# A change to a kernel

A Trainium2 kernel in raw Bass. Each change is traced through the code before it is run; then its result is given, and at the end why.

## The inputs

From the reference program:

~~~python
D_MODEL = 1024
BATCH = 1
SEQ = 512
DEPTH = 1
MEM_LEN = 256
EPS = 1e-6
SSD_HEADS = 16
SSD_HEAD_DIM = 64
SSD_WIDTH = SSD_HEADS * SSD_HEAD_DIM
SSD_GROUPS = 4
SSD_STATE = 128
CONV_WIDTH = 4
SSD_CHUNK = 128
CONV_CH = SSD_WIDTH + 2 * SSD_GROUPS * SSD_STATE
DA_HEADS = 8
DA_HEAD_DIM = 64
DA_V_DIM = 2 * DA_HEAD_DIM
DA_WIDTH = DA_HEADS * DA_V_DIM
Q_BLOCK = 128
NUM_BUCKETS = 32
MAX_DISTANCE = 128
IN_SIZES = (SSD_WIDTH, CONV_CH, SSD_HEADS, DA_WIDTH, DA_WIDTH, DA_WIDTH)
IN_WIDTH = SSD_WIDTH + CONV_CH + SSD_HEADS + 3 * DA_WIDTH
MIX_WIDTH = SSD_WIDTH + DA_WIDTH
CROSS_HEADS = 4
CROSS_HEAD_DIM = D_MODEL // CROSS_HEADS
D_FF = 2816
N_ATTN_HEADS = 8
HEAD_DIM = 64
ATTN_WIDTH = N_ATTN_HEADS * HEAD_DIM
CONV_GROUPS = 8
CONV_WIDTH_2 = 512
CONV_K = 3
D_FF_2 = 4 * D_MODEL
PLE_DIM = 256
SPLIT_SIZES = (ATTN_WIDTH, ATTN_WIDTH, ATTN_WIDTH, CONV_WIDTH_2, CONV_WIDTH_2, CONV_WIDTH_2, D_MODEL, D_MODEL)
D_IN = sum(SPLIT_SIZES)
_drawn_inputs = setup_inputs
def setup_inputs(seed=0):
    out = dict(first_inputs(seed))
    for name, value in second_inputs(seed + 1).items():
        if name != "x":
            out[name + "_2"] = value
    return out
def setup_inputs(seed=0):
    import zlib
    import numpy as np
    out = dict(_drawn_inputs(seed))
    spreads = {}
    factors = {'norm_ffn1_w': 3.701,
     'conv_b': 5.553,
     'd_skip': 5.176,
     'ssd_norm_w': 3.892,
     'subln_w': 4.89,
     'norm_cross_w': 8.0,
     'norm_mem_w': 8.0,
     'norm_ffn2_w': 6.735,
     'g_ple_2': 23.659}
    for name, (base, spread) in spreads.items():
        noise = np.random.default_rng([zlib.crc32(name.encode()), seed]).standard_normal(out[name].shape)
        drawn = base * np.exp(spread * noise) if base else spread * noise
        out[name] = __import__('jax').numpy.asarray(drawn.astype(out[name].dtype))
    for name, factor in factors.items():
        out[name] = (out[name] * factor).astype(out[name].dtype)
    return out
~~~

## The kernel

This version passes the check below. Parts that the changes do not touch are left out, as marked.

~~~python
from contextlib import ExitStack
import numpy as np
import concourse.bass as bass
from concourse import mybir
F32 = mybir.dt.float32
F32R = mybir.dt.float32r
ALU = mybir.AluOpType
ACT = mybir.ActivationFunctionType
AX_X = mybir.AxisListType.X
ds = bass.ds
P = 128
S = 512
# ... lines 13 to 15 left out
FF = 2816
FC = FF // P
ML = 256
MT = ML // P
UC = 8
UNIT = UC * P
# ... lines 22 to 60 left out
for _r, _n in enumerate(ROUNDS):
    ITEMS += [("pair", sum(ROUNDS[:_r]) + _i) for _i in range(_n)] + [("out", 8 * _r + _i) for _i in range(8)]
OP0, RAW0, OPS = {}, {}, []
for _item in ITEMS:
    OP0[_item], RAW0[_item] = len(OPS), len(RAW0) and RAW0[_last] + 2 - (_last[0] == "out")
    OPS += [(_item, _i) for _i in range(7 if _item[0] == "pair" else 2)]
    _last = _item
NOPS, NRAW = len(OPS), RAW0[_last] + 1
FFN2_UNIT = UNIT0["qk2"]
assert FFN2_UNIT % RING == 0 and NRAW % RING == 0 and NOPS % 2 == 0
RAW_TOTAL = UNITS + 2 * NRAW
def slot_shift(unit):
    return (1 if unit < FFN2_UNIT else 2) * NOPS // 2 % RING
def raw_turns(unit):
    return (1 if unit < FFN2_UNIT else 2) * NRAW // RING
def half_slot(f, op):
    return (f * NOPS + op) % HALVES
# ... lines 78 to 94 left out
def build(nc, wstream, xT, memT, pT, cols_d, rows_d, wdt_d, relb_d, consts_d, onehot_d, pen_d, out):
    ctx = ExitStack()
    with ctx:
        sems = {}
        def sem(name):
            if name not in sems:
                sems[name] = ctx.enter_context(nc.semaphore(name))
            return sems[name]
# ... lines 103 to 114 left out
        cursor = [(nc.sbuf_base + 63) // 64 * 64]
        def fixed(name, shape, dt=F32):
            t = nc.alloc_sbuf_tensor_at(name, [P] + shape, dt, offset=cursor[0])
            cursor[0] += (int(np.prod(shape)) * 4 + 63) // 64 * 64
            return t
        x = fixed("x", [DC, S])
        cols = fixed("cols", [NCOLS])
        wdt = fixed("wdt", [8, 16])
        wdt_hi = fixed("wdt_hi", [8, 16], F32R)
        cursor[0] = -(-cursor[0] // LINE) * LINE
        GX_HI, GX_LO = cursor[0], cursor[0] + DC * S * 4
        gx_hi = fixed("gx_hi", [DC, S], F32R)
        gx_lo = fixed("gx_lo", [DC, S], F32R)
        w_raw = fixed("w_raw", [RING, UNIT])
        w_hi = fixed("w_hi", [RING, UNIT], F32R)
        w_lo = fixed("w_lo", [RING, UNIT], F32R)
        consts = fixed("consts", [7 * P])
        rows = fixed("rows", [NROWS])
        rstd_row = fixed("rstd_row", [S])
        sumsq = fixed("sumsq", [S])
        square = fixed("square", [S])
        rfin_row = fixed("rfin_row", [S])
        wdt_lo = fixed("wdt_lo", [8, 16], F32R)
        m_root = fixed("m_root", [MT])
        m_rstd = fixed("m_rstd", [MT])
        xmin = fixed("xmin", [16])
        xsum = fixed("xsum", [16])
        xrec = fixed("xrec", [16])
        y_sq, y_root, y_rstd = xmin, xsum, xrec
        REGION = -(-cursor[0] // 512) * 512
        cursor[0] = REGION + 96 * 1024 + 64
        rstd_col = fixed("rstd_col", [TT])
        root_col = fixed("root_col", [2 * TT])
        eps_col = fixed("eps_col", [1])
        subln = fixed("subln", [1])
        fin = fixed("fin", [32])
        REGION_END = nc.sbuf_usable_end if not callable(nc.sbuf_usable_end) else nc.sbuf_usable_end()
        assert cursor[0] <= REGION_END
        def at(name, kb, shape, dt=F32):
            off = REGION + int(kb * 1024)
            size = int(np.prod(shape)) * 4
            assert off + size <= REGION_END, (name, off + size - REGION_END)
            return nc.alloc_sbuf_tensor_at(name, [P] + shape, dt, offset=off)
        ident, tri_le, ones, flip, neg_ge, neg_ones, tri_lt = (consts[:, i * P:(i + 1) * P] for i in range(7))
        def first(i):
            return isinstance(i, int) and i == 0
        def tile_of(buf, c):
            if isinstance(c, int):
                return buf[:, c, :]
            n = buf.shape[2]
            return buf[:, :, :].rearrange("p a b -> p (a b)")[:, ds(c * n, n)]
        def col(name, i):
            return cols[:, COLS[name] + i:COLS[name] + i + 1]
        def col_at(name, i):
            return cols[:, ds(COLS[name] + i, 1)]
        PHASE = 192
        t_hi = nc.alloc_sbuf_tensor_at("t_hi", [P, DC // 2, 7 * 256], F32R, offset=GX_HI + PHASE)
        t_lo = nc.alloc_sbuf_tensor_at("t_lo", [P, DC // 2, 7 * 256], F32R, offset=REGION + PHASE)
        w_sum = at("w_sum", 28.5, [4, HALF])
        t_raw = at("t_raw", 36.5, [2, 8 * 256])
        x_sq = at("x_sq", 52.5, [DC, S])
        ff_hi = at("ff_hi", 36.5, [8, S], F32R)
        ff_lo = at("ff_lo", 52.5, [8, S], F32R)
        ff_gate = at("ff_gate", 68.5, [S])
        ff_up = at("ff_up", 70.5, [S])
        ff_silu = at("ff_silu", 72.5, [S])
        ff_act = at("ff_act", 74.5, [S])
# ... lines 182 to 187 stand in the diff
        bc = at("bc", 16, [8, S])
        xs_tok = at("xs_tok", 32, [TT, D])
        xs_T = at("xs_T", 48, [8, S])
        conv_in = at("conv_in", 92.5, [S + 3])
        conv_acc = at("conv_acc", 88.5, [S])
        dt_pre = at("dt_pre", 70.5, [TT, SH])
        dt_T = at("dt_T", 64, [S])
        dt_exp = at("dt_exp", 70.75, [TT, SH])
        dt_ln = at("dt_ln", 71, [TT, SH])
        dt = at("dt", 71.25, [TT, SH])
        a_row = at("a_row", 71.5, [SH])
        la = at("la", 71.75, [TT, SH])
        cum = at("cum", 72, [TT, SH])
        ecum = at("ecum", 72.5, [TT, SH])
        to_end = at("to_end", 72.75, [TT, SH])
        e_end = at("e_end", 73, [TT, SH])
        c_dec = at("c_dec", 73.25, [TT, SH])
        cb_m = at("cb_m", 74.5, [2, P])
        b_tok = at("b_tok", 75.5, [2, P])
        decay = at("decay", 76.5, [2, GH, P])
        mix_m = at("mix_m", 80.5, [2, GH, P])
        seg = at("seg", 64, [2, GH, P])
        state = at("state", 84.5, [SG, GH, SHD])
        xdt = at("xdt", 88.5, [2, GH, SHD])
        xdte = at("xdte", 90.5, [2, GH, SHD])
        y_a = at("y_a", 92.5, [GH, SHD])
        y_b = at("y_b", 93.5, [GH, SHD])
        y_c = at("y_c", 94.5, [GH, SHD])
        ysq_tmp = at("ysq_tmp", 69, [GH * SHD])
        ys_hi = at("ys_hi", 16, [DC, S], F32R)
        ys_lo = at("ys_lo", 32, [DC, S], F32R)
        q_T = at("q_T", 48, [AH, S])
        k_T = at("k_T", 64, [AH, S])
        v_tok = at("v_tok", 80, [TT, D])
        NB = P * (1 + 2 + 3 + 4)
        def in_gx(name, kb, shape):
            assert kb * 1024 + int(np.prod(shape)) * 4 <= 2 * DC * S * 4
            return nc.alloc_sbuf_tensor_at(name, [P] + shape, F32, offset=GX_HI + int(kb * 1024))
        prob = in_gx("prob", 4, [2, 2, NB])
        w_T = in_gx("w_T", 24, [NB])
        o_sq = in_gx("o_sq", 29, [S])
        lam_tmp = in_gx("lam_tmp", 29, [SHD])
        rsum = in_gx("rsum", 31, [2, 8])
        rrec = in_gx("rrec", 31.125, [2, 8])
        amin = in_gx("amin", 31.25, [2, 8])
        o_root = in_gx("o_root", 31.5, [TT * AH])
        o_rstd = in_gx("o_rstd", 31.625, [TT * AH])
        lam = in_gx("lam", 31.75, [8])
        o_nrm = in_gx("o_nrm", 0, [2, S])
        o_un = at("o_un", 0, [AH, S])
        bias_h = [square, rfin_row]
        o_hi = at("o_hi", 48, [AH, S], F32R)
        o_lo = at("o_lo", 64, [AH, S], F32R)
        relb = at("relb", 80, [AH])
        onehot = at("onehot", 81, [BIAS_W + 1])
        pen = at("pen", 84, [BIAS_W + 1])
        brow = at("brow", 87, [BIAS_W + 1])
        m_T = at("m_T", 16, [DC, ML])
        m_hi = at("m_hi", 24, [DC, ML], F32R)
        m_lo = at("m_lo", 32, [DC, ML], F32R)
        kx_T = at("kx_T", 0, [DC, ML])
        vx = at("vx", 8, [MT, D])
        px = at("px", 40, [4, ML])
        pxT = at("pxT", 44, [MT, S])
        qx_T = at("qx_T", 48, [DC, S])
        ox_hi = at("ox_hi", 64, [DC, S], F32R)
        ox_lo = at("ox_lo", 80, [DC, S], F32R)
# ... lines 255 to 294 left out
        bank = [ctx.enter_context(nc.psum_tensor(f"bank{i}", [P, S], F32)) for i in range(8)]
# ... lines 296 to 303 left out
        op_done = sem("op_done")
# ... lines 305 to 313 left out
        def wait(eng, s, value):
            if not isinstance(value, int) or value > 0:
                eng.wait_ge(s, value)
# ... lines 317 to 325 left out
        KP = KH // 2
# ... lines 327 to 335 left out
        def _(sp):
# ... lines 337 to 346 left out
            def load_behind_ffn(f):
                for item in ITEMS:
                    for which in range(2 if item[0] == "pair" else 1):
                        sp.wait_ge(op_lo, f * NOPS + OP0[item] + (7 if item[0] == "pair" else 2))
# ... lines 351 to 362 left out
        def _(pool):
# ... lines 364 to 372 left out
            def split_ffn(f):
                for item in ITEMS:
                    o = f * NOPS + OP0[item]
                    if item[0] == "out":
                        h = half_slot(f, OP0[item]) // 2
# ... lines 378 to 381 left out
                    for i, name in enumerate(PRODUCTS):
# ... lines 383 to 387 left out
                        nc.gpsimd.tensor_tensor(op_view(w_lo, f, OP0[item] + i), src,
                                                op_view(w_hi, f, OP0[item] + i).bitcast(F32), ALU.subtract)\
                          .then_inc(op_lo, 1)
            def post_sums(name):
                for m in range(DC):
                    pool.wait_ge(sem("squared"), square_count(name, m + 1))
                    pool.wait_ge(sem("summed"), sum_count(name, m + 1))
                    nc.gpsimd.tensor_tensor(sumsq[:, :], sumsq[:, :], post_sq[:, m, :], ALU.add)\
# ... lines 396 to 410 left out
        def _(pe):
# ... lines 412 to 512 left out
            def ffn(f, stat, row):
                def part(p, i, j):
                    name = PRODUCTS[i]
                    op = OP0["pair", p] + i
# ... lines 517 to 525 left out
                    if j == DC // 2 - 1:
                        mm.then_inc(op_done, 1)
                def pair(p):
                    o, n = f * NOPS + OP0["pair", p], f * FC + p
# ... lines 530 to 536 left out
                    for i in range(0 if p else 4, 7):
# ... lines 538 to 540 left out
                        if i == 4:
                            if p == 1:
                                row()
                            pe.wait_ge(sem("ff_u2"), n + 1)
# ... lines 545 to 550 left out
                def out_round(r):
                    n = ROUNDS[r]
                    def unit(m, k):
                        i = 8 * r + m
                        op = OP0["out", i]
                        if k == 0:
                            pe.wait_ge(op_lo, f * NOPS + op + 2)
# ... lines 558 to 560 left out
                        if k == n - 1:
                            mm.then_inc(op_done, 2)
                    for k in range(n):
                        pe.wait_ge(sem("ffn_act_lo"), f * FC + sum(ROUNDS[:r]) + k + 1)
# ... lines 565 to 569 left out
                for r in range(len(ROUNDS)):
                    for p in range(sum(ROUNDS[:r]), sum(ROUNDS[:r + 1])):
                        pair(p)
# ... lines 573 to 922 left out
        def _(act):
            chain = [0]
            def link(ins):
                chain[0] += 1
                ins.then_inc(sem("act_chain"), 1)
                act.wait_ge(sem("act_chain"), chain[0])
            def round_unit(stage, v, j):
# ... lines 930 to 932 left out
                if isinstance(v, int):
                    act.wait_ge(unit_raw[j], 16 * (v // RING + 1 + turns))
                    first4 = v - (0 if v < FFN2_UNIT else FFN2_UNIT)
                    if first4 < RING:
                        act.wait_ge(op_done, NOPS * (1 if v < FFN2_UNIT else 2) - 2 * (RING - 1 - first4))
# ... lines 938 to 943 left out
                nc.scalar.copy(w_hi[:, (j + slot_shift(UNIT0[stage])) % RING, :], w_raw[:, j, :]).then_inc(unit_hi, 1)
# ... lines 945 to 950 left out
            def round_op(f, op, behind_unit=None):
                item, i = OPS[op]
                if item[0] == "out":
# ... lines 954 to 956 left out
                    wait(act, op_done, f * NOPS + op - HALVES + 1)
                    h = half_slot(f, op) // 2
                    nc.scalar.copy(w_hi[:, h, :], w_raw[:, raw_index(f, item) % RING, :]).then_inc(op_hi, 2)
                    return
                name = PRODUCTS[i]
                if name[0] == "s":
                    act.wait_ge(sem("w_summed"), 4 * (f * FC + item[1]) + int(name[1]))
# ... lines 964 to 969 left out
                else:
                    wait(act, op_done, f * NOPS + op - HALVES + 1)
                nc.scalar.copy(op_view(w_hi, f, op), src).then_inc(op_hi, 1)
# ... lines 973 to 983 left out
            def round_tile(f, j):
                act.wait_ge(sem("t_scaled"), f * DC + 2 * j + 2)
                nc.scalar.copy(t_hi[:, j, 0:768], t_raw[:, j % 2, 0:768]).then_inc(sem("t_hi"), 1)
                act.wait_ge(sem("t_differed"), f * DC // 2 + j + 1)
                nc.scalar.copy(t_hi[:, j, 768:1792], t_raw[:, j % 2, 768:1792]).then_inc(sem("t_hi"), 1)
            def norm(name, stats=1, width=D):
                act.wait_ge(norm_sem("stat"), norm_count("stat", name, 1))
                if stats == 1:
                    ins = nc.scalar.activation(root_col[:, 0:TT], bank[7][:, 0:TT], ACT.Sqrt, bias=eps_col[:, :],
                                               scale=1.0 / width)
                else:
                    ins = nc.scalar.activation(root_col[:, :], bank[7][:, 0:2 * TT], ACT.Copy, scale=1.0 / width)
                ins.then_inc(norm_sem("root"), 1)
            def next_operand(stage, weight, i, j, m, T, src, src_ready):
                act.wait_ge(src_ready, T)
                act.wait_ge(sem("summed"), sum_count(stage, m + 1))
                nc.scalar.activation(square[:, :], tile_of(src, m), ACT.Square).then_inc(sem("squared"), 1)
                nc.scalar.activation(tile_of(gx_hi, m), tile_of(src, m), ACT.Copy, scale=col_at(weight, m))\
                  .then_inc(sem("gx_hi_done"), 1)
            def operand_stage(stage, weight):
                for m in range(8):
                    if m < 5:
                        ahead(stage, 0, 8, m)
                    else:
                        for e in range(2):
                            round_op(1, 2 * (m - 5) + e, FFN2_UNIT - 3 + m - 5)
                    act.wait_ge(tile_free, TILE0[stage] + m + 1)
                    scale_tile(1, weight, m)
                    if m % 2:
                        round_tile(1, m // 2)
                    act.wait_ge(sem("summed"), sum_count(stage, m + 1))
                    nc.scalar.activation(square[:, :], x[:, m, :], ACT.Square).then_inc(sem("squared"), 1)
                for e in range(2):
                    round_op(1, 6 + e, FFN2_UNIT)
            def residual_stage(stage, weight, per, body=4, peel=0, beside=None):
                def block_of(i):
                    for j in range(body):
                        for uu in range(per):
                            ahead(stage, i, body * per, j * per + uu)
                        m = i * body + j
                        next_operand(stage, weight, i, j, m, TILE0[stage] + m + 1, x, tile_free)
                        if beside:
                            beside(m)
                blocks(act, 8 // body, block_of, peel)
            def just_round(stage, per_block=4):
                def block_of(i):
                    for j in range(per_block):
                        ahead(stage, i, per_block, j)
                blocks(act, dict(STAGES)[stage] // per_block, block_of)
            def token_evac(stage, g, dst, scale, n_tiles, func, factor, between=None):
                act.wait_ge(*factor)
                for u in range(4):
                    ahead(stage, 0, 4, 4 * g + u)
                    if between:
                        between(4 * g + u)
                act.wait_ge(unit_done, UNIT0[stage] + 4 * g + 4)
                for t in range(n_tiles):
                    nc.scalar.activation(dst[:, t, g * S:(g + 1) * S], bank[2 + t][:, :], func,
                                         scale=scale[:, t:t + 1]).then_inc(sem("token_free"), 1)
            def ffn(f, norm_name, last):
                def next_cast(op):
                    n = op + HALVES
                    if n < NOPS:
                        round_op(f, n)
                    elif (n - NOPS) % 2 and n < NOPS + HALVES - 2:
                        v = (FFN2_UNIT if f else 0) + (n - NOPS) // 2
                        round_unit("qk2" if f else "xbc", v, v % RING)
                def silu(p):
# ... lines 1052 to 1057 stand in the diff
                for r in range(len(ROUNDS)):
                    first_pair = sum(ROUNDS[:r])
                    for p in range(first_pair, first_pair + ROUNDS[r]):
                        o = OP0["pair", p]
                        behind = p > first_pair
                        if behind and p > 1:
                            silu(p - 1)
                        next_cast(o)
                        next_cast(o + 1)
# ... lines 1067 to 1074 stand in the diff
                            norm(norm_name)
                    silu(first_pair + ROUNDS[r] - 1)
                    act_hi(first_pair + ROUNDS[r] - 1)
                    for m in range(8):
                        o = OP0["out", 8 * r + m]
                        next_cast(o)
                        next_cast(o + 1)
                        if r == len(ROUNDS) - 1:
                            last(m)
            def mix_operand(m):
                act.wait_ge(sem("x_added"), 16 + m + 1)
                act.wait_ge(sem("summed"), sum_count("ffn1_out", m + 1))
                nc.scalar.activation(square[:, :], x[:, m, :], ACT.Square).then_inc(sem("squared"), 1)
                nc.scalar.activation(gx_hi[:, m, :], x[:, m, :], ACT.Copy, scale=col("norm_mix_w", m))\
                  .then_inc(sem("gx_hi_done"), 1)
            def final_operand(m):
                act.wait_ge(sem("x_added"), 24 + 16 + m + 1)
                act.wait_ge(sem("summed"), sum_count("ffn2_out", m + 1))
                nc.scalar.activation(square[:, :], x[:, m, :], ACT.Square).then_inc(sem("squared"), 1)
                act.wait_ge(sem("xw_ready"), m + 1)
                nc.scalar.activation(gx_hi[:, m, :], x[:, m, :], ACT.Copy, scale=col("g_pre_mix_2", m))\
                  .then_inc(sem("gx_hi_done"), 1)
                nc.scalar.activation(square2[:, :], x[:, m, :], ACT.Square).then_inc(sem("squared2"), 1)
            for dst, src in ((relb[0:32, :], relb_d), (onehot[0:32, :], onehot_d), (pen[0:AH, :], pen_d),
                             (cols[:, :], cols_d)):
                act.dma_start(dst, src).then_inc(sem("small_in"), 16)
            for half in range(2):
                ms = slice(4 * half, 4 * half + 4)
                act.dma_start(x[:, ms, :], xT.rearrange("(m p) s -> p m s", p=P)[:, ms, :])\
                   .then_inc(sem(f"x_in{half}"), 16)
            for dst, src in ((consts[:, :], consts_d), (wdt[:, :, :], wdt_d),
                             (rows[:, :], bass.AP(rows_d.tensor, 0, [[0, P], [1, NROWS]]))):
                act.dma_start(dst, src).then_inc(sem("setup_in"), 16)
            for op in range(4):
                round_op(0, op)
            act.wait_ge(sem("brow_ready"), 2)
            act.dma_start(bias_r, brow[0:AH, :]).then_inc(sem("brow_out"), 16)
            for m in range(DC):
                if m % 4 == 0:
                    act.wait_ge(sem(f"x_in{m // 4}"), 16)
                scale_tile(0, "norm_ffn1_w", m)
                if m % 2:
                    round_tile(0, m // 2)
            for op in range(4, HALVES):
                round_op(0, op)
            for m in range(DC):
                nc.scalar.activation(x_sq[:, m, :], x[:, m, :], ACT.Square).then_inc(sem("x_squared"), 1)
            act.wait_ge(sem("setup_in"), 16 * 3)
            nc.scalar.copy(wdt_hi[:, :, :], wdt[:, :, :]).then_inc(sem("wdt_hi"), 1)
            act.wait_ge(sem("brow_out"), 16)
            act.dma_start(bias_t, bass.AP(bias_r.tensor, 0, [[BIAS_W + 1, AH], [0, P], [1, BIAS_W + 1]]))\
               .then_inc(sem("bias_spread"), 16)
            ffn(0, "n_ffn1", mix_operand)
            def xbc(x_part):
                def block_of(i):
                    for j in range(4):
                        c = i * 4 + j
                        ahead("xbc", i, 4, j)
                        if first(i) and j == 0:
                            norm("n_mix")
                        act.wait_ge(sem("xbc_conv"), c * 4 + 4)
                        dst = tile_of(xs_T, c) if x_part else tile_of(bc, c - 8)
                        nc.scalar.activation(dst, conv_acc[:, :], ACT.Silu).then_inc(sem("xbc_silu"), 1)
                return block_of
            for i in range(2):
                xbc(True)(i)
            with act.Fori(2, 4) as i:
# ... lines 1142 to 1145 left out
            link(nc.scalar.activation(dt_exp[:, :, :], dt_exp[:, :, :], ACT.Exp))
# ... lines 1147 to 1154 left out
            for n in range(TT * SG + 2):
                if n < TT * SG:
# ... lines 1157 to 1165 left out
                    link(ins)
# ... lines 1167 to 1194 left out
            def exps(h, n0, n1):
                for n in range(n0, n1):
# ... lines 1197 to 1202 left out
            for h in range(AH + 1):
                if h < AH:
                    exps(h, 0, 3)
                if h > 0:
                    act.wait_ge(sem("turned"), h)
                    wait(act, sem("o_mm"), h - 1)
                    nc.scalar.copy(w_T[:, 0:S], bank[5][:, :]).then_inc(sem("wT_act"), 1)
# ... lines 1210 to 1223 left out
            for h in range(AH):
                act.wait_ge(sem("o_nrmd"), h + 1)
                nc.scalar.copy(o_hi[:, h, :], o_nrm[:, h % 2, :]).then_inc(sem("o_hi"), 1)
# ... lines 1227 to 1245 left out
            for n in range(XH * TT + 4):
# ... lines 1247 to 1252 left out
                if n > 3 and (n - 4) % TT == TT - 1:
                    for e in range(2):
                        c = 2 * ((n - 4) // TT) + e
                        act.wait_ge(sem("ox_mm"), c + 1)
                        nc.scalar.copy(ox_hi[:, c, :], bank[7 - 6 * e][:, :]).then_inc(sem("ox_hi"), 1)
# ... lines 1258 to 1268 left out
            def side(n):
                ahead("conv2", 0, SIDE, n)
                if n % 3 == 0 and 0 < n <= 12:
                    c = n // 3 - 1
                    act.wait_ge(sem("cv_out"), c + 1)
                    nc.scalar.copy(cv_hi[:, c, :], cacc[:, :]).then_inc(sem("cv_hi"), 1)
            side(0)
            side(1)
            nc.scalar.copy(stick_r[:, :, :], consts[:, 4 * P:6 * P].rearrange("p (a b) -> p a b", a=2))\
              .then_inc(sem("stick_r"), 1)
            for p in range(KP + 1):
# ... lines 1280 to 1289 left out
                if p > 0:
                    act.wait_ge(sem("o2_mm"), 2 * p)
                    nc.scalar.copy(o2_hi[:, p - 1, :], bank[0][:, :]).then_inc(sem("o2_hi"), 1)
                if p < KP:
                    for h in (2 * p, 2 * p + 1):
                        act.wait_ge(sem("sp_masked"), h + 1)
                        wait(act, sem("o2_mm"), h - 1)
                        nc.scalar.copy(sp_hi[h % 2][:, :], sp_buf[h % 2][:, :]).then_inc(sem("sp_hi"), 1)
# ... lines 1298 to 1316 left out
            with act.Fori(0, 2) as i:
                for j in range(4):
# ... lines 1319 to 1321 left out
                    nc.scalar.copy(tile_of(gx_hi, c), br_m[:, :]).then_inc(sem("gx_hi_done"), 1)
# ... lines 1323 to 1339 left out
            def up_stage(stage, half):
                def block_of(i):
                    for j in range(4):
# ... lines 1343 to 1350 left out
                        nc.scalar.copy(tile_of(up_hi, c), up_a[:, :]).then_inc(sem("up_hi"), 1)
# ... lines 1352 to 1357 left out
            for k in range(2):
                nc.scalar.copy(p_hi[:, k, :], p_T[:, k, :]).then_inc(sem("p_hi"), 1)
# ... lines 1360 to 1384 left out
        def _(dve):
            chain = [0]
            def link(ins):
                chain[0] += 1
                ins.then_inc(sem("dve_chain"), 1)
                dve.wait_ge(sem("dve_chain"), chain[0])
# ... lines 1391 to 1402 left out
            def add_square(stage, m):
                dve.wait_ge(sem("squared"), square_count(stage, m + 1))
                dve.wait_ge(sem("summed"), sum_count(stage, m + 1))
                nc.vector.tensor_tensor(sumsq[:, :], sumsq[:, :], square[:, :], ALU.add).then_inc(sem("summed"), 1)
            def add_square2(m):
                dve.wait_ge(sem("squared2"), m + 1)
                dve.wait_ge(sem("summed2"), m + 1)
                nc.vector.tensor_tensor(sumsq2[:, :], sumsq2[:, :], square2[:, :], ALU.add)\
# ... lines 1411 to 1416 left out
            def residual_stage(stage, weight, per, alpha, norm_name, body=4, peel=0, beside=None, banks=2):
                start_sums()
                def block_of(i):
                    for j in range(body):
                        m = i * body + j
                        dve.wait_ge(unit_done, UNIT0[stage] + m * per + per)
                        nc.vector.scalar_tensor_tensor(out=tile_of(x, m), in0=bank[j % banks][:, :], scalar=alpha,
                                                       in1=tile_of(x, m), op0=ALU.mult, op1=ALU.add)\
# ... lines 1425 to 1430 left out
            def scaled_tiles(stage, dst, count, scale=None, body=4, row=None, first=0):
                def block_of(i):
                    for j in range(body):
# ... lines 1434 to 1437 left out
                        if scale is None:
                            ins = nc.vector.tensor_tensor(tile_of(dst, c), src, r, ALU.mult)
                        else:
                            ins = nc.vector.scalar_tensor_tensor(out=tile_of(dst, c), in0=src, scalar=scale, in1=r,
# ... lines 1442 to 1444 left out
            def sum_weights(f, p, names=(1, 2, 3, 4)):
                item = ("pair", p)
                n = 4 * (f * FC + p)
                m = lambda a, b: raw_half(f, item, a - 1, b - 1)
                for i in names:
                    a, b, op = {1: (m(2, 1), m(2, 2), ALU.add), 2: (w_sum[:, 0, :], m(1, 1), ALU.subtract),
# ... lines 1451 to 1457 left out
                    if p:
                        dve.wait_ge(op_lo, f * NOPS + OP0["pair", p - 1] + PRODUCTS.index(f"s{i}") + 1)
                    elif f:
                        dve.wait_ge(op_lo, NOPS)
                    nc.vector.tensor_tensor(w_sum[:, i - 1, :], a, b, op).then_inc(sem("w_summed"), 1)
            def differ(f, j):
                g = t_raw[:, j % 2, :].rearrange("p (a b) -> p a b", a=8)
                dve.wait_ge(sem("t_scaled"), f * DC + 2 * j + 2)
                if j > 1:
                    dve.wait_ge(sem("t_lo"), f * DC + 2 * (j - 1))
                nc.vector.tensor_tensor(g[:, 3, :], g[:, 7, :], g[:, 0, :], ALU.subtract)
                link(nc.vector.tensor_tensor(g[:, 5, :], g[:, 2, :], g[:, 7, :], ALU.subtract))
                link(nc.vector.tensor_tensor(g[:, 4, :], g[:, 5, :], g[:, 0, :], ALU.add))
                nc.vector.tensor_tensor(g[:, 6, :], g[:, 1, :], g[:, 4, :], ALU.subtract)\
                  .then_inc(sem("t_differed"), 1)
            def split_tile(f, j):
                for i, ts in enumerate((slice(0, 768), slice(768, 1792))):
                    dve.wait_ge(sem("t_hi"), f * DC + 2 * j + i + 1)
                    if i:
                        dve.wait_ge(sem("t_differed"), f * DC // 2 + j + 1)
                    nc.vector.tensor_tensor(t_lo[:, j, ts], t_raw[:, j % 2, ts], t_hi[:, j, ts].bitcast(F32),
                                            ALU.subtract).then_inc(sem("t_lo"), 1)
            def operand_stage(stage):
                start_sums()
                for m in range(8):
                    dve.wait_ge(unit_done, UNIT0[stage] + m + 1)
                    nc.vector.tensor_tensor(x[:, m, :], bank[m % 2][:, :], x[:, m, :], ALU.add).then_inc(tile_free, 1)
                    if m % 2:
                        add_square(stage, m - 1)
                        differ(1, m // 2)
                        split_tile(1, m // 2)
                        add_square(stage, m)
                    if m == 4:
                        sum_weights(1, 0)
            def ffn(f, norm_name, last):
                n0, o0 = f * FC, f * NOPS
                def halves(p):
                    b = 2 * (1 - p % 2)
                    return (bank[b][:, 0:256], bank[b][:, 256:512], bank[b + 1][:, 0:256], bank[b + 1][:, 256:512])
                def c21(p):
                    dve.wait_ge(op_done, o0 + OP0["pair", p] + 7)
                    dve.wait_ge(sem("ff_u2"), n0 + p + 1)
                    wait(dve, sem("ffn_act"), n0 + p)
                    nc.vector.tensor_tensor(ff_up[:, 0:256], halves(p)[3], ff_u2[:, :], ALU.add)\
                      .then_inc(sem("ff_up"), 1)
                def c12(p):
                    wait(dve, sem("ffn_silu"), n0 + p)
                    nc.vector.tensor_tensor(ff_gate[:, 256:512], halves(p)[2], ff_u2[:, :], ALU.add)\
                      .then_inc(sem("ff_q"), 1)
                def gate_left(p):
                    dve.wait_ge(op_done, o0 + OP0["pair", p] + 5)
                    wait(dve, sem("ffn_silu"), n0 + p)
                    nc.vector.tensor_tensor(ff_gate[:, 0:256], halves(p)[0], rstd_row[:, 0:256], ALU.mult)\
                      .then_inc(sem("ff_x"), 1)
                def gate_right(p):
                    dve.wait_ge(sem("ff_q"), n0 + p + 1)
                    nc.vector.tensor_tensor(ff_gate[:, 256:512], ff_gate[:, 256:512], rstd_row[:, 256:512], ALU.mult)\
                      .then_inc(sem("ff_gate"), 1)
                def act_mult(p):
                    dve.wait_ge(sem("ffn_silu"), n0 + p + 1)
                    dve.wait_ge(sem("ff_up"), n0 + p + 1)
                    dve.wait_ge(sem("ff_c22"), n0 + p + 1)
                    wait(dve, sem("ffn_act_lo"), n0 + p)
                    nc.vector.tensor_tensor(ff_act[:, :], ff_silu[:, :], ff_up[:, :], ALU.mult)\
                      .then_inc(sem("ffn_act"), 1)
                def act_lo(p, slot):
                    dve.wait_ge(sem("ffn_act_hi"), n0 + p + 1)
# ... lines 1525 to 1536 stand in the diff
                    link(nc.vector.tensor_tensor(ff_u3[:, :], halves(p)[3], ff_u2[:, :], ALU.add))
                    wait(dve, sem("ffn_act"), n0 + p)
                    nc.vector.tensor_tensor(ff_up[:, 256:512], halves(p)[2], ff_u3[:, :], ALU.add)\
                      .then_inc(sem("ff_c22"), 1)
                for r in range(len(ROUNDS)):
                    first_pair, n = sum(ROUNDS[:r]), ROUNDS[r]
                    for p in range(first_pair, first_pair + n):
                        behind = p > first_pair
                        ahead_ = p + 1 < first_pair + n
                        if behind:
                            c21(p - 1)
                            c12(p - 1)
                            if p > 1:
                                gate_right(p - 1)
                        if ahead_:
                            sum_weights(f, p + 1, (1, 2))
                        if p == 1:
                            norm_row(norm_name)
                            gate_left(0)
                            gate_right(0)
                        if behind and p > 1:
                            act_mult(p - 1)
                        u2(p)
                        if ahead_:
                            sum_weights(f, p + 1, (3,))
                        if p == 1:
                            act_mult(0)
                        c22(p)
                        if behind:
                            act_lo(p - 1, p - 1 - first_pair)
                        if p > 0:
                            gate_left(p)
                        if ahead_:
                            sum_weights(f, p + 1, (4,))
                        if p == 0:
                            norm_column(norm_name)
                    p = first_pair + n - 1
                    c21(p)
                    c12(p)
                    gate_right(p)
                    act_mult(p)
                    act_lo(p, n - 1)
                    if r == len(ROUNDS) - 1:
                        start_sums()
                        if f:
                            nc.vector.memset(sumsq2[:, :], 0.0).then_inc(sem("summed2"), 1)
                    else:
                        sum_weights(f, p + 1)
                    for m in range(8):
                        i = f * 24 + 8 * r + m
                        dve.wait_ge(op_done, o0 + OP0["out", 8 * r + m] + 2)
                        wait(dve, sem("x_added"), i)
                        nc.vector.scalar_tensor_tensor(out=ff_out[:, :], in0=bank[4 + i % 3][:, :], scalar=0.5,
                                                       in1=rstd_row[:, :], op0=ALU.mult, op1=ALU.mult)\
                          .then_inc(sem("out_read"), 1)
                        dve.wait_ge(sem("out_read"), i + 1)
                        nc.vector.tensor_tensor(x[:, m, :], x[:, m, :], ff_out[:, :], ALU.add)\
                          .then_inc(sem("x_added"), 1)
                        if r == len(ROUNDS) - 1:
                            last(m)
            def mix_operand(m):
                add_square("ffn1_out", m)
                split_lo("ffn1_out", "norm_mix_w", m, x)
            def final_operand(m):
                add_square("ffn2_out", m)
                dve.wait_ge(sem("x_added"), 24 + 16 + m + 1)
# ... lines 1603 to 1612 left out
            link(nc.vector.memset(eps_col[:, :], EPS))
# ... lines 1614 to 1627 left out
            link(nc.vector.memset(conv_in[:, 0:3], 0.0))
            def conv_block(i):
                for j in range(4):
# ... lines 1631 to 1639 left out
                    nc.vector.tensor_scalar(conv_acc[:, :], conv_in[:, 0:S], col_at("conv_w", c),
                                            col_at("conv_b", c), ALU.mult, ALU.add).then_inc(sem("xbc_conv"), 1)
                    for k in range(1, 4):
                        dve.wait_ge(sem("xbc_conv"), c * 4 + k)
                        nc.vector.scalar_tensor_tensor(out=conv_acc[:, :], in0=conv_in[:, k:k + S],
                                                       scalar=col_at("conv_w", c + 16 * k), in1=conv_acc[:, :],
                                                       op0=ALU.mult, op1=ALU.add).then_inc(sem("xbc_conv"), 1)
# ... lines 1647 to 1652 left out
            for t in range(TT):
                ins = nc.vector.scalar_tensor_tensor(out=dt_pre[:, t, :], in0=bank[6][:, t * SH:(t + 1) * SH],
                                                     scalar=rstd_col[:, t:t + 1], in1=bias,
                                                     op0=ALU.mult, op1=ALU.add)
            link(ins)
# ... lines 1658 to 1668 left out
            link(nc.vector.tensor_tensor(dt[:, :, :], dt_ln[:, :, :], dt_pre[:, :, :], ALU.max))
# ... lines 1670 to 1676 left out
            link(nc.vector.tensor_copy(cum[:, :, :], r3(bank[7][:, 0:TT * SH])))
# ... lines 1678 to 1685 left out
            def ssd_front(n):
# ... lines 1687 to 1693 left out
                link(nc.vector.tensor_tensor(xdt[:, b, :, :], cell(xs_tok, t, g), heads(dt[:, t, hs]), ALU.mult))
# ... lines 1695 to 1699 left out
            def ssd_back(n):
# ... lines 1701 to 1709 left out
                nc.vector.tensor_tensor(y_b[:, :, :], r4(bank[4 + b][:, 0:256]), y_a[:, :, :], ALU.add)\
                  .then_inc(sem("y_step"), 1)
                if t > 0:
# ... lines 1713 to 1715 left out
                    nc.vector.tensor_tensor(y_b[:, :, :], y_b[:, :, :], y_c[:, :, :], ALU.add)\
                      .then_inc(sem("y_step"), 1)
                    link(nc.vector.tensor_tensor(state[:, g, :, :], state[:, g, :, :], heads(c_dec[:, t, hs]),
                                                 ALU.mult))
                    nc.vector.tensor_tensor(state[:, g, :, :], r4(bank[6 + b][:, 0:256]), state[:, g, :, :],
                                            ALU.add)
# ... lines 1722 to 1739 left out
            link(nc.vector.reciprocal(y_rstd[:, :], y_root[:, :]))
# ... lines 1741 to 1752 left out
            for n, (a, b) in enumerate((("lambda_q1", "lambda_k1"), ("lambda_q2", "lambda_k2"))):
                nc.vector.tensor_tensor_reduce(lam_tmp[:, :], r(a), r(b), 1.0, 0.0, ALU.mult, ALU.add,
                                               lam[:, n:n + 1]).then_inc(sem("lam_dots"), 1)
                dve.wait_ge(sem("lam_dots"), n + 1)
            link(nc.vector.tensor_scalar(subln[:, :], col("subln_w", 0), 1.0 - LAMBDA_INIT, None, ALU.mult))
            dve.wait_ge(sem("lam_exp"), 1)
            link(nc.vector.tensor_tensor(lam[:, 4:5], lam[:, 3:4], lam[:, 2:3], ALU.subtract))
            link(nc.vector.tensor_scalar(lam[:, 5:6], lam[:, 4:5], -LAMBDA_INIT, None, ALU.add))
            def combine(h):
                b = h % 2
                dve.wait_ge(sem("exped"), 8 * (h + 1))
                link(nc.vector.reciprocal(rrec[:, b, :], rsum[:, b, :]))
                link(nc.vector.tensor_scalar(rrec[:, b, 4:8], rrec[:, b, 4:8], lam[:, 5:6], None, ALU.mult))
# ... lines 1766 to 1769 left out
                link(ins)
                for i in range(TT):
                    a, e = P * (i * (i + 1) // 2), P * ((i + 1) * (i + 2) // 2)
                    p0, p1 = prob[:, b, 0, a:e], prob[:, b, 1, a:e]
                    ins = nc.vector.scalar_tensor_tensor(out=p0, in0=p1, scalar=rrec[:, b, 4 + i:5 + i], in1=p0,
                                                         op0=ALU.mult, op1=ALU.add)
                ins.then_inc(sem("diffed"), 1)
            def biased(h, n):
# ... lines 1778 to 1780 left out
                nc.vector.tensor_tensor_reduce(
                    prob[:, h % 2, c, P * (i * (i + 1) // 2):P * ((i + 1) * (i + 2) // 2)],
                    bank[2 + (8 * h + n) % 3][:, 0:w], bias_h[h % 2][:, S - w:S], 1.0, -NEG, ALU.add, ALU.min,
                    amin[:, h % 2, c * 4 + i:c * 4 + i + 1]).then_inc(sem("score_read"), 1)
            for h in range(AH + 1):
# ... lines 1786 to 1803 left out
                if h != AH - 1:
                    m = min(h, AH - 1)
                    dve.wait_ge(unit_done, UNIT0["mix_ssd"] + m + 1)
                    nc.vector.tensor_tensor(x[:, m, :], bank[1][:, :], x[:, m, :], ALU.add).then_inc(tile_free, 1)
# ... lines 1808 to 1821 left out
            def memory_tile(m):
                dve.wait_ge(sem("m_square"), m + 1)
                dve.wait_ge(sem("m_sum"), m + 1)
                nc.vector.tensor_tensor(m_sum[:, :], m_sum[:, :], m_sq[:, :], ALU.add).then_inc(sem("m_sum"), 1)
# ... lines 1826 to 1834 left out
            link(nc.vector.tensor_copy(m_row[:, :], bank[6][:, 0:ML]))
# ... lines 1836 to 1838 left out
            for n in range(XH * TT + 5):
# ... lines 1840 to 1849 left out
                if 0 < n <= XH * TT:
                    k = n - 1
                    dve.wait_ge(sem("x_exp"), k + 1)
                    link(nc.vector.reciprocal(xrec[:, k:k + 1], xsum[:, k:k + 1]))
# ... lines 1854 to 1860 left out
            link(nc.vector.tensor_scalar(fin[:, 8:12], root_col[:, 0:4], EPS, None, ALU.add))
            link(nc.vector.reciprocal(fin[:, 12:16], fin[:, 8:12]))
# ... lines 1863 to 1865 left out
            link(nc.vector.reciprocal(fin[:, 24:32], fin[:, 16:24]))
# ... lines 1867 to 1872 left out
            link(nc.vector.tensor_copy(rfin_row[:, :], bank[7][:, :]))
# ... lines 1874 to 1882 left out
            link(nc.vector.memset(cprod[:, 0:2], 0.0))
            def side(n):
# ... lines 1885 to 1897 left out
                if n % 3 == 1:
                    dve.wait_ge(tile_free, TILE0["conv2"] + n + 1)
                    link(nc.vector.tensor_tensor(cprod[:, 2:2 + S], cc_t[:, :], cu_t[:, :], ALU.mult))
                    link(nc.vector.tensor_scalar(cacc[:, :], cprod[:, 0:S], col("w_conv_2", c), None, ALU.mult))
                    for k in (1, 2):
                        link(nc.vector.scalar_tensor_tensor(out=cacc[:, :], in0=cprod[:, k:k + S],
                                                            scalar=col("w_conv_2", 4 * k + c), in1=cacc[:, :],
                                                            op0=ALU.mult, op1=ALU.add))
# ... lines 1906 to 1911 left out
            for p in range(KP + 1):
                pair = (2 * p, 2 * p + 1) if p < KP else ()
                for h in pair:
# ... lines 1915 to 1921 left out
                for h in pair:
# ... lines 1923 to 1928 left out
                    for j in range(TT):
                        v = sp_buf[b][:, diag[j]:diag[j] + P]
                        ins = nc.vector.tensor_tensor(v, v, tri_lt, ALU.mult)
# ... lines 1932 to 1934 left out
                for h in pair:
# ... lines 1936 to 1940 left out
                for h in pair:
# ... lines 1942 to 1948 left out
                for h in pair:
                    dve.wait_ge(sem("w_exp"), h + 1)
                    for j in range(TT):
                        w = w_buf[h % 2][:, diag[j]:diag[j] + P]
                        ins = nc.vector.scalar_tensor_tensor(out=w, in0=w, scalar=-NEG, in1=tri_lt, op0=ALU.min,
# ... lines 1954 to 1957 left out
            with dve.Fori(0, 2) as i:
                for j in range(4):
# ... lines 1960 to 1967 left out
                    nc.vector.tensor_tensor(br_m[:, :], br_a[:, :], br_b[:, :], ALU.add).then_inc(sem("mixed"), 1)
# ... lines 1969 to 1979 left out
            def post(name, norm_name, weight, next_weight, src, next_norm):
                if norm_name == "n_post":
                    norm(norm_name)
                for m in range(DC):
                    wait(dve, sem(f"{name}_x"), m)
                    link(nc.vector.scalar_tensor_tensor(out=pn_t[:, :], in0=src[:, m, :], scalar=col(weight, m),
                                                        in1=rstd_row[:, :], op0=ALU.mult, op1=ALU.mult))
                    nc.vector.tensor_tensor(x[:, m, :], x[:, m, :], pn_t[:, :], ALU.add)\
# ... lines 1988 to 2024 left out
            def down_block_b(i):
                for j in range(4):
# ... lines 2027 to 2029 left out
                    nc.vector.tensor_tensor(fm, bank[j % 2][:, :], fm, ALU.add).then_inc(tile_free, 1)
# ... lines 2031 to 2043 left out
            for m in range(DC):
# ... lines 2045 to 2048 left out
                link(nc.vector.tensor_tensor(ple_o[:, m, :], ple_g[:, :], proj[:, m, :], ALU.mult))
                nc.vector.tensor_tensor(ple_o[:, m, :], ple_o[:, m, :], x[:, m, :], ALU.add)\
# ... lines 2051 to 2062 left out
def _ffn_units(w_in, w_out):
    order = [0, 2, 4, 6, 1, 3, 5, 7]
    halves = lambda w: w.reshape(-1, P, UC, P)[:, :, order, :].reshape(-1, P, UNIT)
    pairs = _interleave(halves(_units(w_in[:, :FF])), halves(_units(w_in[:, FF:])))
# ... lines 2067 to 2139 left out
~~~

## The check

Each version is built for the chip and then run in the instruction-level simulator with its race detector on. The run must end, and the outputs must be finite and agree with the reference within bounds. A version can fail by a data race, a semaphore race, a deadlock, NaN or inf, wrong values, a read of memory that it has not written, or a refusal by the build. The simulator fills memory that was never written with NaN and refuses most reads of bytes that still belong to an earlier tile. The race detector takes semaphore waits and drains, with what follows from them, as order. Queue order serves between TensorE's matmuls and transposes, except in the row-tile case below; on another engine it does not order a compute instruction's write after an earlier compute instruction's read, whatever the distance. It also counts as data races, when nothing orders them, two engines on one PSUM bank and 32-partition quadrant, reads included; two matmuls from different row tiles of one tiling mode into one bank and quadrant; and two Pool instructions in which different Q7 cores both read or both write the same 16 partitions, the cores being counted from each operand's start partition. A wait on an engine's compute instruction covers its earlier compute instructions. Most reads of SBUF or PSUM bytes last written under another tensor's name are refused, padding included.

## Change 1, to the kernel above

~~~diff
--- before.py
+++ after.py
@@ -182,6 +182,7 @@
         ff_u2 = at("ff_u2", 76.5, [256])
         ff_u3 = at("ff_u3", 77.5, [256])
         ff_out = at("ff_out", 78.5, [S])
+        ff_y = at("ff_y", 94, [256])
         sumsq2 = at("sumsq2", 88, [S])
         square2 = at("square2", 90, [S])
         z_tok = at("z_tok", 0, [TT, D])
@@ -1052,6 +1053,10 @@
                     act.wait_ge(sem("ff_gate"), f * FC + p + 1)
                     wait(act, sem("ffn_act"), f * FC + p)
                     nc.scalar.activation(ff_silu[:, :], ff_gate[:, :], ACT.Silu).then_inc(sem("ffn_silu"), 1)
+                def copy_y(p):
+                    act.wait_ge(op_done, f * NOPS + OP0["pair", p] + 3)
+                    wait(act, sem("ff_u2"), f * FC + p)
+                    nc.scalar.copy(ff_y[:, :], bank[2 * (1 - p % 2)][:, 256:512]).then_inc(sem("ff_y"), 1)
                 def act_hi(p):
                     act.wait_ge(sem("ffn_act"), f * FC + p + 1)
                     nc.scalar.copy(ff_hi[:, (p - first_pair) % 8, :], ff_act[:, :]).then_inc(sem("ffn_act_hi"), 1)
@@ -1067,8 +1072,11 @@
                         if p == 1:
                             next_cast(o + 2)
                             silu(0)
-                        if behind:
+                        if behind and p > 1:
                             act_hi(p - 1)
+                        copy_y(p)
+                        if p == 1:
+                            act_hi(0)
                         for i in range(3 if p == 1 else 2, 7):
                             next_cast(o + i)
                         if p == 0:
@@ -1525,12 +1533,10 @@
                     nc.vector.tensor_tensor(ff_lo[:, slot, :], ff_act[:, :], ff_hi[:, slot, :].bitcast(F32),
                                             ALU.subtract).then_inc(sem("ffn_act_lo"), 1)
                 def u2(p):
-                    dve.wait_ge(op_done, o0 + OP0["pair", p] + 3)
+                    dve.wait_ge(sem("ff_y"), n0 + p + 1)
                     wait(dve, sem("ff_q"), n0 + p)
                     wait(dve, sem("ff_c22"), n0 + p)
-                    x_, y_ = halves(p)[0:2]
-                    link(nc.vector.tensor_copy(ff_u3[:, :], y_))
-                    nc.vector.tensor_tensor(ff_u2[:, :], x_, ff_u3[:, :], ALU.add).then_inc(sem("ff_u2"), 1)
+                    nc.vector.tensor_tensor(ff_u2[:, :], halves(p)[0], ff_y[:, :], ALU.add).then_inc(sem("ff_u2"), 1)
                 def c22(p):
                     dve.wait_ge(op_done, o0 + OP0["pair", p] + 4)
                     dve.wait_ge(sem("ff_u2"), n0 + p + 1)
~~~

### Trace

1. The diff, hunk by hunk.
 - Hunk 1 adds `ff_y = at("ff_y", 94, [256])`, which is 1 KiB of SBUF at 94 to 95 KiB of the region.
 - Hunk 2 adds `copy_y(p)` on the scalar engine. It waits for `op_done` at pair op + 3 and `ff_u2` at f*FC+p, copies the right half of bank 2*(1-p%2) to `ff_y`, and increments new semaphore `ff_y`.
 - Hunk 3 runs `copy_y(p)` after the early casts and `silu`. `act_hi(p-1)` stays before it for p > 1, and `act_hi(0)` moves after `copy_y(1)`.
 - Hunk 4 changes `u2`. It waits for `ff_y` at n0+p+1 instead of `op_done`, drops the copy into `ff_u3` with its `link`, and adds bank half 0 to `ff_y`.

2. Space and neighbours of `ff_y`. The region is 96 KiB + 64 bytes before the next fixed tensors, so 95 KiB fits. `conv_in` covers 92.5 KiB plus 2060 bytes, to about 94.51 KiB, so it overlaps, as do `y_b`, `y_c`, `v_tok` and `ox_lo`. Could one be live during an FFN? `conv_in[:, 0:3]`, cleared by the vector engine, lies below 94 KiB. The visible users of 94 to 95 KiB belong to stages between the two FFNs. In FFN 2, `copy_y` waits on `op_done` above NOPS, which covers earlier TensorE reads of `ox_lo`. Tensors in lines 255 to 294 are not shown.

3. Legality and first write. `u2` now takes one PSUM input, `halves(p)[0]`, and one SBUF input. The Trainium skill's PSUM page allows at most one PSUM tensor input to a vector instruction, so this form is legal. `copy_y` writes all 256 columns of `ff_y` before `u2` reads them under that name.

4. PSUM sharing. For p=0 the banks are 2 and 3, and for p=1 they are 0 and 1. Could the scalar read of bank b meet TensorE or the vector engine? `u2(p)` reads bank b only after `ff_y`, and `gate_left(p)` comes later on the vector queue. Before op 4 TensorE executes `pe.wait_ge(sem("ff_u2"), n + 1)`, which now implies that the copy finished. Op 3 may run beside the copy, exactly as it could run beside the old vector reads of bank b under the same `op_done` + 3 threshold; `c22`'s operands place its result in bank b+1 (step 7). The PSUM page keeps engines apart by bank and quadrant, and these are different banks.

5. Removed waits. The old `link` in `u2` also ordered vector instructions. `ff_u2` is overwritten after `c21(p-1)` and `c12(p-1)` read it: `wait(dve, sem("ff_q"), n0 + p)` covers both. `ff_u3` is rewritten in `c22(p)` after the read in `c22(p-1)`: `wait(dve, sem("ff_c22"), n0 + p)` covers that. `ff_y` is reused only after `ff_u2` at f*FC+p. No data race appears here.

6. Cast distance. `operand_stage` casts ops 0 to 5 at m = 5 to 7, then 6 and 7, before `ffn(1, ...)`. `next_cast(op)` starts at op + HALVES, so HALVES is 8. `next_cast(o + k)` during pair p therefore casts op o+8+k, which is product k+1 of pair p+1, for k up to 5, unless pair p is the last of its round. For an "s" product the cast runs `act.wait_ge(sem("w_summed"), 4 * (f * FC + item[1]) + int(name[1]))`.

7. Which products are early? The `PRODUCTS` list is left out, but the arithmetic constrains it. `differ` builds g3 = g7-g0, g5 = g2-g7, g4 = g5+g0 and g6 = g1-g4, and the weight sums begin s1 = m21+m22, s2 = s1-m11. This is the seven-product Winograd scheme. `u2` is P1+P6 and is ready after op 3. `c22`, ready after op 4, adds `halves(p)[3]` and `halves(p)[2]`, namely P7 and P5. So the first four products are P1, P5, P6 and P7. Three of those use summed weights, and only four sums exist. Hence sum 3 or sum 4 is needed among product indices 0 to 3.

8. When are sums 3 and 4 made? In the vector loop `sum_weights(f, p + 1, (1, 2))` precedes `u2(p)`. `sum_weights(f, p + 1, (3,))` follows `u2(p)`, and `(4,)` follows `gate_left(p)`. Does the scalar queue now need sum 3 before `copy_y(p)`? The likely case is P7 = s3 at index 3, since the vector loop makes sum 3 straight after `u2`.

9. Run f=0, p=0 for that case. `next_cast(0)` and `next_cast(1)` cast ops 8 and 9, indices 1 and 2 of pair 1, which need sums 1 and 2; these precede `u2(0)`. `copy_y(0)` then runs, `u2(0)` follows, and sums 3 and 4 bring `w_summed` to 8. The later casts proceed.

10. Run p=1, with o=7. The scalar queue runs `next_cast(7)`, `next_cast(8)`, then the special `next_cast(o + 2)` = `next_cast(9)`. That is op 17, index 3 of pair 2, whose first op is 14. It waits for `w_summed` at 4*2+3 = 11. The vector queue has made 4 + 4 + 2 = 10 when it reaches `u2(1)`, which waits for `ff_y` at 2. That increment comes from `copy_y(1)`, behind `next_cast(9)` and `silu(0)` on the scalar queue. `sum_weights(f, 2, (3,))`, which would give 11, stands behind `u2(1)`. Each queue waits on the other. Formerly `u2(1)` waited only on TensorE's `op_done`, so sum 3 came through.

11. Does another product order escape? With the late sum at index 1 or 2, `next_cast(0)` or `next_cast(1)` at p=0 needs sum 3 or 4 of pair 1 before `copy_y(0)`, while that sum follows `u2(0)`. At index 0, `next_cast(6)` at the end of p=0 needs a late sum of pair 2, which follows `u2(1)`, while `copy_y(1)` stands behind that cast. Sum 4 comes later than sum 3, so swapping numbers does not help.

12. Middle and last trips, for completeness: at p=5 `next_cast(o + 2)` comes after `copy_y(5)`, so index 3 is harmless there, and `act_hi(4)` waits on `act_mult(4)`, which precedes `u2(5)`. At the last pair of a round no sum is pending before `u2`. Moving `act_hi(0)` is correct, because `act_mult(0)` follows `u2(1)`.

13. Weighing. The memory, bank and reuse checks close on the printed lines. The cycle of step 10 does not depend on timing and is met in the first FFN. The expected result is a hang, with the scalar engine held at `w_summed` 11 and the vector engine at `ff_y` 2.

Verdict before the run: it deadlocks (chance of passing: 4 in 100).

### Result

The version deadlocked.

~~~text
DeadlockException: Deadlock detected!
simulate(): machine quiescent with 41 timeline(s) still parked — deadlock:
  core 0 I-13226: parked on SemWait { wait: SyncWait { sync_type: semaphore, id: 193, ant_name: Some("w_summed"), wait_mode: sem_ge_imm, wait_value: Some(11), wait_reg: None }, receive_overhead_ns: 4 }
  core 0 I-1657: parked on SemWait { wait: SyncWait { sync_type: semaphore, id: 119, ant_name: Some("ff_u2"), wait_mode: sem_ge_imm, wait_value: Some(2), wait_reg: None }, receive_overhead_ns: 29 }
  core 0 I-16744: parked on SemWait { wait: SyncWait { sync_type: semaphore, id: 201, ant_name: Some("ff_y"), wait_mode: sem_ge_imm, wait_value: Some(2), wait_reg: None }, receive_overhead_ns: 11 }
  core 0 I-212: parked on SemWait { wait: SyncWait { sync_type: semaphore, id: 108, ant_name: Some("op_lo"), wait_mode: sem_ge_imm, wait_value: Some(21), wait_reg: None }, receive_overhead_ns: 0 }
  core 0 I-627: parked on SemWait { wait: SyncWait { sync_type: 
~~~

## Trying a fix

Step 10 found this fault. The message shows I-13226 parked on `w_summed` 11, the demand of `next_cast(9)`, and I-16744 on `ff_y` 2, the wait of `u2(1)`. I-1657 is held on `ff_u2` 2 behind them; the text is cut. The cast must follow `copy_y(1)`.

~~~diff
--- before.py
+++ after.py
@@ -1071,5 +1071,4 @@
                         next_cast(o + 1)
                         if p == 1:
-                            next_cast(o + 2)
                             silu(0)
                         if behind and p > 1:
@@ -1078,5 +1077,5 @@
                         if p == 1:
                             act_hi(0)
-                        for i in range(3 if p == 1 else 2, 7):
+                        for i in range(2, 7):
                             next_cast(o + i)
                         if p == 0:
~~~

`copy_y(1)`, no longer behind `next_cast(9)`, itself waits for `op_done` 10 and `ff_u2` 1, so `u2(1)` and sum 3 follow, and the moved cast finds `w_summed` 11. `silu(0)` and `act_hi(0)` now precede that cast; their chain needs the operands of ops up to 11, cast during p=0, and `act_mult(0)` does not need op 17. The cast order is unchanged. The left-out row code and tensors beside `ff_y` remain a modest risk. Chance of passing: 84 in 100.

The patched version passed the check.

The run confirms that the cycle is gone and that no second fault was behind it; the patched version was not run on a chip. The patch cures the fault. It gives up the early cast of op 17, which now also follows `act_hi(0)`, more order than `ff_y` needs. "The cast must follow" is too strong: sum 3 issued before `u2(1)` would also do. "cast during p=0" misses that ops 0 to 7 are cast before the FFN.

## Why change 1 failed

The code decides the case: each engine's stream stops at an unmet wait, and nothing behind it on that queue is issued. In the original kernel the only wait of `u2` on another engine was for TensorE's `op_done`, so sum 3 could follow and release the cast. No timing avoids the cycle, so a chip would hang too (not run); the Trainium skill's page on debugging hangs lists unsatisfiable semaphore waits as a cause.

The trace in hindsight. The trace's forecast was right, and step 10 decided it. Its "only" passes over the old `u2`'s waits on `ff_q` and `ff_c22`, which the vector engine's own queue raises.

Steps 7 and 8 inferred the product order, since `PRODUCTS` is left out. The parked value and the pass of the patch together settle it: index 3 is `s3`. With `s3` at index 0, the cast of op 7, which is index 0 of pair 1 and is cast before the FFN, would already park on `w_summed` 7, not 11. Step 11's other orders are thereby moot. The 4 sums counted for pair 0 rest on a call that is not printed; the parked wait is consistent with the total of 10. The trace named no second fault, and the patched version, which keeps `ff_y` at 94 KiB, bears out steps 2 to 5 under this check.

To carry over. When part of a step moves to another engine's queue, list every wait ahead of the new instruction there, and check whether any needs work that the consumer's own queue issues after waiting for it; include special cases of single trips, such as the early `next_cast(o + 2)` at `p == 1`.
